# A change to a kernel

A Trainium2 kernel in Tile. Each change is traced through the code before it is run; then its result is given, and at the end why.

## The inputs

From the reference program:

~~~python
D_MODEL = 1024
BATCH = 1
SEQ = 2048
DEPTH = 1
A_HEADS = 8
A_HEAD_DIM = 64
A_WIDTH = A_HEADS * A_HEAD_DIM
DECAY_LORA = 64
ICLR_LORA = 64
DECAY_SCALE = 0.6065306597
GN_EPS = 64e-5
B_HEADS = 8
QK_NOPE_DIM = 64
QK_ROPE_DIM = 32
V_HEAD_DIM = 64
Q_LORA_RANK = 256
KV_LORA_RANK = 128
B_WIDTH = B_HEADS * V_HEAD_DIM
ROPE_THETA = 10000.0
Q_BLOCK = 128
NORM_EPS = 1e-6
N_BRANCHES = 2
SHIFT_COLS = 3 * A_WIDTH + DECAY_LORA + ICLR_LORA
IN_COLS = SHIFT_COLS + A_WIDTH + Q_LORA_RANK + KV_LORA_RANK + QK_ROPE_DIM + B_WIDTH + N_BRANCHES * D_MODEL
kernel_name = 'hybrid_rwkv7_mla_gated_block'
_drawn_inputs = setup_inputs
def setup_inputs(seed: int = 0) -> dict:
    key = jax.random.key(seed)
    ks = jax.random.split(key, 24)
    n = lambda i, shape, s=1.0: s * jax.random.normal(ks[i], shape, jnp.float32)
    x = n(0, (BATCH, SEQ, D_MODEL))
    positions = (jnp.arange(SEQ, dtype=jnp.int32)[None, :]
                 + jax.random.randint(ks[1], (BATCH, 1), 0, 1024, dtype=jnp.int32))
    return {
        'x': x,
        'positions': positions,
        'g_pre': 1.0 + n(2, (D_MODEL,), 0.05),
        'w_in': n(3, (D_MODEL, IN_COLS), D_MODEL ** -0.5),
        'b_gate': n(4, (N_BRANCHES * D_MODEL,), 0.01),
        'mu_shift': jax.random.uniform(ks[5], (SHIFT_COLS,), jnp.float32),
        'w0': n(6, (A_WIDTH,), 0.5),
        'w_decay_up': n(7, (DECAY_LORA, A_WIDTH), 0.1),
        'a0': n(8, (A_WIDTH,), 0.5),
        'w_iclr_up': n(9, (ICLR_LORA, A_WIDTH), 0.5 * ICLR_LORA ** -0.5),
        'k_k': 0.85 + n(10, (A_WIDTH,), 0.05),
        'k_a': 1.0 + n(11, (A_WIDTH,), 0.05),
        'r_k': n(12, (A_HEADS, A_HEAD_DIM), 0.1),
        'gn_gain': 1.0 + n(13, (A_WIDTH,), 0.05),
        'gn_bias': n(14, (A_WIDTH,), 0.01),
        'w_out_a': n(15, (A_WIDTH, D_MODEL), A_WIDTH ** -0.5),
        'g_q': 1.0 + n(16, (Q_LORA_RANK,), 0.05),
        'w_uq': n(17, (Q_LORA_RANK, B_HEADS * (QK_NOPE_DIM + QK_ROPE_DIM)), Q_LORA_RANK ** -0.5),
        'g_kv': 1.0 + n(18, (KV_LORA_RANK,), 0.05),
        'w_ukv': n(19, (KV_LORA_RANK, B_HEADS * (QK_NOPE_DIM + V_HEAD_DIM)), KV_LORA_RANK ** -0.5),
        'w_out_b': n(20, (B_WIDTH, D_MODEL), B_WIDTH ** -0.5),
        'w_o': n(21, (D_MODEL, D_MODEL), D_MODEL ** -0.5),
        'g_post': 1.0 + n(22, (D_MODEL,), 0.05),
    }
def setup_inputs(seed=0):
    import zlib
    import numpy as np
    out = dict(_drawn_inputs(seed))
    spreads = {}
    factors = {'b_gate': 8.0,
     'k_k': 48.352,
     'gn_bias': 64.0,
     'g_q': 8.0,
     'g_kv': 8.0,
     'w0': 3.061,
     'w_decay_up': 6.136,
     'w_iclr_up': 2.937,
     'k_a': 8.0,
     'r_k': 2.729,
     'gn_gain': 8.0}
    for name, (base, spread) in spreads.items():
        noise = np.random.default_rng([zlib.crc32(name.encode()), seed]).standard_normal(out[name].shape)
        drawn = base * np.exp(spread * noise) if base else spread * noise
        out[name] = __import__('jax').numpy.asarray(drawn.astype(out[name].dtype))
    for name, factor in factors.items():
        out[name] = (out[name] * factor).astype(out[name].dtype)
    return out
~~~

## The kernel

This version passes the check below. Parts that the changes do not touch are left out, as marked.

~~~python
import math
from contextlib import ExitStack
import concourse.bass as bass
import concourse.tile as tile
from concourse import mybir
from concourse.masks import make_identity
from concourse._compat import with_exitstack
F32 = mybir.dt.float32
F32R = mybir.dt.float32r
I32 = mybir.dt.int32
BF16 = mybir.dt.bfloat16
AF = mybir.ActivationFunctionType
ALU = mybir.AluOpType
AX = mybir.AxisListType
PSUM = bass.MemoryType.PSUM
DRAM = bass.MemoryType.DRAM
P = 128
D = 1024
KC = D // P
HD = 64
NP = 4
# ... lines 22 to 33 left out
def f32(ap):
    return ap.bitcast(F32)
# ... lines 36 to 49 left out
def hybrid_layer(ctx, tc, x, positions, g_pre, w_in, b_gate, mu_shift, w0, w_decay_up, a0, w_iclr_up, k_k, k_a,
                 r_k, gn_gain, gn_bias, w_out_a, g_q, w_uq, g_kv, w_ukv, w_out_b, w_o, g_post, out, dbg=None):
    nc = tc.nc
    V, A, G, PE = nc.vector, nc.scalar, nc.gpsimd, nc.tensor
    T = x.shape[0]
    NS = T // 512
# ... lines 56 to 67 left out
    mask = const("mask", [P, P], 1.0)
    for r in range(2):
        G.affine_select(out=mask[r * HD:(r + 1) * HD, 0:HD], in_=mask[r * HD:(r + 1) * HD, 0:HD],
                        pattern=[[1, HD]], compare_op=ALU.is_gt, fill=0.0, base=0, channel_multiplier=-1)
        G.affine_select(out=mask[r * HD:(r + 1) * HD, HD:P], in_=mask[r * HD:(r + 1) * HD, HD:P],
                        pattern=[[1, HD]], compare_op=ALU.is_ge, fill=0.0, base=0, channel_multiplier=-1)
    nmask = const("nmask", [P, P], 0.0)
    G.affine_select(out=nmask, in_=nmask, pattern=[[-1, P]], compare_op=ALU.is_ge, fill=-1e30, base=0,
                    channel_multiplier=1)
    nmaskT = const("nmaskT", [P, P], 0.0)
    G.affine_select(out=nmaskT, in_=nmaskT, pattern=[[1, P]], compare_op=ALU.is_ge, fill=-1e30, base=0,
                    channel_multiplier=-1)
# ... lines 80 to 95 left out
    for i in range(NP + 2):
# ... lines 97 to 103 left out
        else:
            for k in (0, 16):
                G.affine_select(out=selw, in_=selw, pattern=[[0, P]], compare_op=ALU.not_equal, fill=1.0,
                                base=-(32 * (i - NP) + 2 + k), channel_multiplier=1)
# ... lines 108 to 110 left out
        G.affine_select(out=nbias, in_=nbias, pattern=[[0, 1]], compare_op=ALU.not_equal, fill=EPS, base=-r,
                        channel_multiplier=1)
# ... lines 113 to 115 left out
        G.affine_select(out=losgn[32 * r:32 * r + 32], in_=losgn[32 * r:32 * r + 32], pattern=[[0, 1]],
                        compare_op=ALU.is_ge, fill=0.0, base=-16, channel_multiplier=1)
    rows = ip.tile([68, P], F32, name="rows")
    at = {}
# ... lines 120 to 124 left out
        at[name] = r0
# ... lines 126 to 130 left out
    with tc.tile_pool(name="ps0", bufs=1, space=PSUM) as ps0:
        pp = ps0.tile([P, 512], F32, name="pp")
# ... lines 133 to 154 left out
    d_ya = {(p, s): dtile(f"d_ya{p}_{s}", [P, 512]) for p in range(NP) for s in range(NS)}
# ... lines 156 to 158 left out
    d_q = [dtile(f"d_q{i}", [2, HD, 32, 32]) for i in range(2)]
    d_lat = {(i, s): dtile(f"d_lat{i}_{s}", [P, 512]) for i in range(3) for s in range(NS)}
    with tc.tile_pool(name="rp", bufs=1) as rp, tc.tile_pool(name="rps", bufs=1, space=PSUM) as rps:
# ... lines 162 to 170 left out
        V.tensor_tensor(ang, posf.unsqueeze(2).to_broadcast(W), ifr.unsqueeze(1).to_broadcast(W), op=ALU.mult)
        parts = []
        rest = ang
        for k, step in enumerate((65536.0, 64.0)):
# ... lines 175 to 186 left out
        def reduce_turns(t):
            V.tensor_scalar(tmp2, t, MAGIC, MAGIC, op0=ALU.add, op1=ALU.subtract)
            V.tensor_tensor(t, t, tmp2, op=ALU.subtract)
        from fractions import Fraction
        inv2pi = Fraction(0.15915494309189533577) + Fraction(-9.839338337591243e-18)
        for pt, step in parts:
            c = (inv2pi * Fraction(step)) % 1
            for lvl in range(4):
# ... lines 195 to 201 left out
                V.tensor_tensor(frac, frac, tmp, op=ALU.add)
        h1 = float(Fraction(int(inv2pi * 2 ** 14), 2 ** 14))
        hpart = rp.tile(W, F32, name="hpart")
        V.tensor_scalar(hpart, rest, MAGIC / 1024.0, MAGIC / 1024.0, op0=ALU.add, op1=ALU.subtract)
        V.tensor_tensor(rest, rest, hpart, op=ALU.subtract)
# ... lines 207 to 209 left out
        for h in (h1, h2, h3):
            V.tensor_scalar(tmp, hpart, h, None, op0=ALU.mult)
            reduce_turns(tmp)
            V.tensor_tensor(frac, frac, tmp, op=ALU.add)
        V.tensor_scalar(tmp, rest, float(inv2pi), None, op0=ALU.mult)
        V.tensor_tensor(frac, frac, tmp, op=ALU.add)
# ... lines 216 to 220 left out
        V.tensor_scalar(tmp, frac, TWO_PI, lim, op0=ALU.mult, op1=ALU.min)
        V.tensor_scalar(tmp, tmp, -lim, None, op0=ALU.max)
        A.activation(sin_t, tmp, AF.Sin)
        V.tensor_scalar(frac, frac, 0.25, None, op0=ALU.add)
        reduce_turns(frac)
        V.tensor_scalar(tmp, frac, TWO_PI, lim, op0=ALU.mult, op1=ALU.min)
# ... lines 227 to 233 left out
        for s in range(NS):
            pr = rps.tile([P, 512], F32, name="pr", tag="pr", bufs=2)
            for i in range(4):
                PE.transpose(pr[:, i * P:(i + 1) * P], cs[:, s * 4 + i, :], ident)
            rt = rp.tile([P, 512], F32, name="rt", tag="rt", bufs=2)
            A.copy(rt, pr)
            nc.sync.dma_start(d_rope[:, s * 512:(s + 1) * 512], rt)
    def load_xT(pool, psp, ptag, s, first):
        XH = [pool.tile([P, 4, 512], F32R, name=f"xh{k}", tag=f"xh{k}", bufs=1) for k in range(2)]
        XL = [pool.tile([P, 4, 512], F32R, name=f"xl{k}", tag=f"xl{k}", bufs=1) for k in range(2)]
        for i in range(4):
# ... lines 245 to 247 left out
            if first:
# ... lines 249 to 251 left out
                G.tensor_scalar(ss, ss, 1.0 / D, EPS, op0=ALU.mult, op1=ALU.add)
                G.tensor_tensor(rstd_all[:, tt:tt + 1], ss, mhalf[:, 0:1], op=ALU.pow)
            V.scalar_tensor_tensor(xt, xt, rstd_all[:, tt:tt + 1], g_rep, op0=ALU.mult, op1=ALU.mult)
            for k in range(2):
                pt = psp.tile([P, 512], F32, name="xps", tag=ptag, bufs=2)
                for c in range(4):
                    PE.transpose(pt[:, c * P:(c + 1) * P], xt[:, (4 * k + c) * P:(4 * k + c + 1) * P], ident)
                pv = pt.rearrange("p (c t) -> p c t", c=4)
                hi = XH[k][:, :, i * P:(i + 1) * P]
                A.copy(hi, pv)
                V.tensor_tensor(XL[k][:, :, i * P:(i + 1) * P], pv, f32(hi), op=ALU.subtract)
        return XH, XL
    def split(hi, lo, src, ehi, elo):
        (ehi.copy if ehi is A else ehi.tensor_copy)(hi, src)
        elo.tensor_tensor(lo, src, f32(hi), op=ALU.subtract)
    def load_w(pool, src, nk, n, elo=None, bufs=3, tag="w", pieces=None):
        res = []
        for k0 in range(0, nk, 4):
            m = min(4, nk - k0)
            raw = pool.tile([P, m, P], F32, name=f"{tag}raw", tag=f"{tag}raw", bufs=2)
            for lo_, n_, ap in (pieces or [(0, n, src)]):
                nc.sync.dma_start(raw[:, :, lo_:lo_ + n_],
# ... lines 274 to 276 left out
            split(wh[:, :, 0:n], wl[:, :, 0:n], raw[:, :, 0:n], A, elo or G)
            res += [(wh[:, c, 0:n], wl[:, c, 0:n]) for c in range(m)]
        return res
    def mm3(ps, pairs):
        n = len(pairs)
        for i, ((lh, ll), (rh, rl)) in enumerate(pairs):
            PE.matmul(ps, lhsT=lh, rhs=rh, start=(i == 0), stop=False)
            PE.matmul(ps, lhsT=lh, rhs=rl, start=False, stop=False)
            PE.matmul(ps, lhsT=ll, rhs=rh, start=False, stop=(i == n - 1))
    def proj(ps, w, X):
        XH, XL = X
        mm3(ps, [(w[c], (XH[c // 4][:, c % 4, :], XL[c // 4][:, c % 4, :])) for c in range(KC)])
    g_rep = cp.tile([P, D], F32, name="g_rep")
    nc.sync.dma_start(g_rep, g_pre.rearrange("(o n) -> o n", o=1).to_broadcast([P, D]))
    with ExitStack() as st:
# ... lines 292 to 312 stand in the diff
            f = sb.tile([P, 512], F32, name="fsh", tag="fsh", bufs=2)
            V.scalar_tensor_tensor(f[:, 1:512], ps[:, 1:512], dcol(OMU, j), mf[:, 0:511], op0=ALU.mult, op1=ALU.add)
            V.scalar_tensor_tensor(f[:, 0:1], ps[:, 0:1], dcol(OMU, j), halo[:, j:j + 1], op0=ALU.mult, op1=ALU.add)
            G.tensor_copy(halo[:, j:j + 1], mf[:, 511:512])
            return f
        def wtile(c0, n=P):
            return load_w(sb, w_in[:, c0:c0 + n], KC, n)
        def pj():
            return pp.tile([P, 512], F32, name="pj", tag="pj", bufs=2)
        Xlast = [None]
        def proj_seg(s):
            X = load_xT(sb, pp, "pj", s, True)
            cols_ = slice(s * 512, (s + 1) * 512)
            ps = pj()
            proj(ps, wtile(1536), X)
            f = shift(ps, 12)
            A.activation(f[0:HD, :], f[0:HD, :], AF.Tanh)
            nc.sync.dma_start(d_wa[s], f)
            yield
            for p in range(NP):
                ps = pj()
                proj(ps, wtile(512 + p * P), X)
                f = shift(ps, 4 + p)
                nc.sync.dma_start(d_f["k", p, s], f)
                yield
            for i, c0 in enumerate((C_CQ, C_CQ + P, C_CKV)):
                ps = pj()
                proj(ps, wtile(c0), X)
                f = sb.tile([P, 512], F32, name="lat", tag="fsh", bufs=2)
                A.copy(f, ps)
                nc.sync.dma_start(d_lat[i, s], f)
                yield
            ps = pj()
            k1 = w_in[:, C_KPE:C_KPE + 32]
            proj(ps[0:HD, :], load_w(sb, None, KC, HD, pieces=[(0, 32, k1), (32, 16, k1[:, 16:32]),
                                                               (48, 16, k1[:, 0:16])]), X)
            rt = sb.tile([P, 512], F32, name="rtab", tag="mf", bufs=2)
            nc.sync.dma_start(rt[0:HD], d_rope[0:HD, cols_])
            ra = sb.tile([P, 512], F32, name="ra", tag="fsh", bufs=2)
            rb = sb.tile([P, 512], F32, name="rb", tag="fsh", bufs=2)
            V.tensor_tensor(ra[0:32], ps[0:32, :], rt[0:32, :], op=ALU.mult)
            V.tensor_tensor(rb[0:32], ps[32:64, :], rt[32:64, :], op=ALU.mult)
            G.tensor_tensor(ra[0:32], ra[0:32], rb[0:32], op=ALU.add)
            kr = [sb.tile([P, 512], F32R, name=f"kr{k}", tag="mf", bufs=2) for k in range(2)]
            split(kr[0][0:32], kr[1][0:32], ra[0:32], G, G)
            for k in range(2):
                G.dma_start(d_kr[:, k, cols_], kr[k][0:32])
            yield
            for p in range(NP):
                for nm, c0, j in (("r", 0, 0), ("v", 1024, 8)):
                    ps = pj()
                    proj(ps, wtile(c0 + p * P), X)
                    f = shift(ps, j + p)
                    nc.sync.dma_start(d_f[nm, p, s], f)
                    yield
            Xlast[0] = X
        def uv_new():
            return sb.tile([P, 2, NP, HD], F32, name="uv", tag="uv", bufs=5)
# ... lines 371 to 384 stand in the diff
                A.activation(sq, kf, AF.Square, scale=col("kk", p))
                PE.matmul(n2[32 * p:32 * p + 32, :], lhsT=s_hd, rhs=sq, start=True, stop=(p >= 2),
# ... lines 387 to 393 stand in the diff
                A.activation(sq, f, AF.Square)
                w = i // 2
                PE.matmul(n2[32 * w:32 * w + 32, :], lhsT=(s_cq, s_kv)[w], rhs=sq, start=False, stop=(i >= 1),
                          skip_group_check=True)
            nr = t_("sqe", 2)
            V.tensor_scalar(nr, n2, nbias[:, 0:1], 1e-24, op0=ALU.add, op1=ALU.max)
            A.activation(nr, nr, AF.Sqrt)
            V.reciprocal(nr, nr)
            nh = sb.tile([P, 256], F32R, name="nh", tag="sqe", bufs=2)
            A.copy(nh, nr)
            Rn = sb.tile([P, 256], F32R, name="Rn", tag="Rn", bufs=1)
            V.scalar_tensor_tensor(Rn, f32(nh), losgn[:, 0:1], nr, op0=ALU.mult, op1=ALU.add)
            yield
            for i in range(3):
                f = lats[i]
                bc = pp.tile([P, 512], F32, name="bc", tag="e", bufs=1)
                PE.matmul(bc[:, 0:256], lhsT=selr[:, NP + (i == 2), :], rhs=Rn, start=True, stop=True)
# ... lines 411 to 414 left out
                G.dma_start((d_cq[s][:, i, :, :] if i < 2 else d_kv[s])[:, :, cs_], lhl)
            hl = [sb.tile([P, 256], F32R, name=f"hl{k}", tag=f"hl{k}", bufs=1) for k in range(2)]
            for k in range(2):
                a_, b_ = slice(k * HD, (k + 1) * HD), slice((1 - k) * HD, (2 - k) * HD)
                G.tensor_copy(hl[k][a_, :], wat[a_, :])
                V.tensor_tensor(hl[k][b_, :], wat[a_, :], f32(hl[k][a_, :]), op=ALU.subtract)
            pcs = E["pcs"]
            for p in range(NP):
                kf, rf, vf = kfs[p], t_("rf", 2), t_("vf", 5)
                for n_, f_ in (("r", rf), ("v", vf)):
                    nc.sync.dma_start(f_, d_f[n_, p, s][:, cs_])
# ... lines 426 to 434 stand in the diff
                G.tensor_scalar(th, th, 0.5, 0.5, op0=ALU.mult, op1=ALU.add)
                cum = t_("cum")
                V.tensor_tensor_scan(cum, scanm.rearrange("p c t -> p (c t)"), th, 0.0, op0=ALU.mult, op1=ALU.add)
                Pt = sb.tile([P, 4, HD + 1], F32, name="Pt", tag="Pt", bufs=1)
                G.memset(Pt[:, :, 0:1], 1.0)
                c4 = cum.rearrange("p (c t) -> p c t", c=4)
                A.activation(Pt[:, :, 1:HD + 1], c4, AF.Exp, scale=-DS)
                Pi = t_("Pi")
                A.activation(Pi, cum, AF.Exp, scale=DS)
                G.tensor_copy(pcs[:, :, p:p + 1], Pt[:, :, HD:HD + 1])
                u = t_("u")
                G.tensor_scalar(u, ta, dcol(HKA, p), dcol(OKA, p), op0=ALU.mult, op1=ALU.add)
                G.tensor_scalar(ta, ta, 0.5, 0.5, op0=ALU.mult, op1=ALU.add)
                rn = pp.tile([P, 512], F32, name="rn", tag="e", bufs=1)
# ... lines 449 to 455 stand in the diff
                V.tensor_tensor(kk, kk, ta, op=ALU.mult)
                V.tensor_tensor(u, u, kf, op=ALU.mult)
                BK = sb.tile([P, 4, P], F32, name="BK", tag="BK", bufs=4)
                lo, hi = slice(0, HD), slice(HD, P)
                V.tensor_tensor(BK[lo, :, 0:HD], v4(kk)[lo], v4(Pi)[lo], op=ALU.mult)
                V.tensor_tensor(BK[hi, :, 0:HD], v4(u)[hi], v4(Pi)[hi], op=ALU.mult)
                G.tensor_tensor(BK[lo, :, HD:P], v4(u)[lo], v4(Pi)[lo], op=ALU.mult)
                G.tensor_tensor(BK[hi, :, HD:P], v4(kk)[hi], v4(Pi)[hi], op=ALU.mult)
# ... lines 464 to 487 stand in the diff
                for c in range(4):
                    PE.transpose(pb[:, c * P:(c + 1) * P], bs[:, c, :], ident)
                BT = sb.tile([P, 4, P], F32, name="BT", tag="BT", bufs=4)
# ... lines 491 to 509 stand in the diff
                    PE.transpose(pv[:, p, :], E["vf"][p][:, i * P:(i + 1) * P], ident)
                for c2 in range(2):
                    for h in range(2):
                        dst = uvs[2 * i + c2][(1 - h) * HD:(2 - h) * HD, h, :, :]
                        src = pv[c2 * HD:(c2 + 1) * HD, :, h * HD:(h + 1) * HD]
                        if h == 0:
# ... lines 516 to 524 stand in the diff
                t3 = tq[:, 0:m * n].rearrange("p (r n) -> p r n", r=m)
# ... lines 526 to 534 stand in the diff
                (nc.sync if k else A).dma_start(dq[1].rearrange("q (i k) n -> q i k n", k=2)[:, :, k, :], Xg[b])
            for h in range(2):
                for j in range(2):
# ... lines 538 to 554 stand in the diff
            for u in range(16):
                for h in range(2):
                    b = h * HD
                    PE.matmul(px[b:b + 32, u, :], lhsT=FT[b + 32:b + 64, u, :], rhs=X[b + 32:b + 64, u, 32:64],
# ... lines 559 to 621 stand in the diff
            pts = [pp.tile([P, 2, 2, P], F32, name="ypt", tag=f"Y{k}", bufs=1) for k in range(2)]
            for i in range(2):
                y = ys[i]
                yf = y.rearrange("p q h d -> p (q h) d")
                m16 = sb.tile([P, 8], F32, name="m16", tag="m16", bufs=2)
# ... lines 627 to 633 stand in the diff
                G.tensor_scalar(v16, v16, 1.0 / HD, GN_EPS, op0=ALU.mult, op1=ALU.add)
                G.tensor_tensor(v16, v16, mhalf[:, 0:8], op=ALU.pow)
                V.tensor_tensor(yf, yf, v16.unsqueeze(2).to_broadcast([P, 8, HD]), op=ALU.mult)
                for p in range(NP):
# ... lines 638 to 702 stand in the diff
    with ExitStack() as st:
        sb = st.enter_context(tc.tile_pool(name="p2", bufs=1))
        pp = st.enter_context(tc.tile_pool(name="p2s", bufs=1, space=PSUM))
        kvl = sb.tile([P, 2, T], F32R, name="kvl")
        for s in range(NS):
            G.dma_start(kvl[:, :, s * 512:(s + 1) * 512], d_kv[s])
        rtab = sb.tile([P, T], F32, name="rtab2")
        nc.sync.dma_start(rtab[HD:P, :], d_rope[HD:P, :])
# ... lines 711 to 715 left out
        G.affine_select(out=k98, in_=k98, pattern=[[0, 1]], compare_op=ALU.is_ge, fill=0.0, base=97,
                        channel_multiplier=-1)
        for i in range(4):
            G.tensor_copy(KH[i][96:128, :], k98[96:128, 0:1].to_broadcast([32, T]))
# ... lines 720 to 729 left out
        osel = sb.tile([P, NS, HD], F32, name="osel")
        G.memset(osel, 1.0)
        for g in range(NS):
            G.memset(osel[:, g, 0:NS], 0.0)
            G.memset(osel[:, g, g:g + 1], 1.0)
        bsel = sb.tile([P, NS, P], F32, name="bsel")
        G.memset(bsel, 0.0)
        for g in range(NS):
            for h in range(2):
                sl = bsel[h * HD:(h + 1) * HD, g, h * HD:(h + 1) * HD]
                G.affine_select(out=sl, in_=sl, pattern=[[0, HD]], compare_op=ALU.not_equal, fill=1.0, base=-g,
# ... lines 741 to 748 left out
        for t in range(NT):
            ps = pp.tile([P, 512], F32, name="pv2", tag="st", bufs=2)
            ts_ = slice(t * P, (t + 1) * P)
            mm3(ps, [((kvl[:, 0, ts_], kvl[:, 1, ts_]), (vh, vl))])
            A.copy(Vt[:, t, :], ps)
        cnt = 0
        for p in range(NP):
# ... lines 756 to 761 left out
            for s in range(NS):
                ps = pp.tile([P, 512], F32, name="pk", tag="m1", bufs=1)
                ss_ = slice(s * 512, (s + 1) * 512)
                mm3(ps, [((kwh, kwl), (kvl[:, 0, ss_], kvl[:, 1, ss_]))])
                for h in range(2):
                    b = slice(h * HD, (h + 1) * HD)
                    A.copy(KH[kb0 + h][0:HD, ss_], ps[b, :])
                    V.tensor_tensor(KL[kb0 + h][0:HD, ss_], ps[b, :], f32(KH[kb0 + h][0:HD, ss_]), op=ALU.subtract)
            qw = []
            for h in range(2):
                hd = 2 * p + h
                qs = w_uq[:, hd * 96:(hd + 1) * 96]
                qw.append(load_w(sb, None, 2, P, bufs=3, tag="wq",
                                 pieces=[(0, 96, qs), (96, 16, qs[:, 80:96]), (112, 16, qs[:, 64:80])]))
            psum_s = pp.tile([P, 512], F32, name="psum_s", tag="sum", bufs=1)
            Ou = sb.tile([P, NS, 512], F32, name="Ou", tag="Ou", bufs=1)
            for g in range(NS):
# ... lines 779 to 782 left out
                gs_ = slice(g * 512, (g + 1) * 512)
                for h in range(2):
                    q_h, q_l = QH[qi0 + h], QL[qi0 + h]
                    kh, kl = KH[kb0 + h], KL[kb0 + h]
                    ps = pp.tile([P, 512], F32, name="pq", tag="m1", bufs=1)
                    mm3(ps, [(qw[h][c], (cqt[:, c, 0, :], cqt[:, c, 1, :])) for c in range(2)])
                    A.copy(q_h[0:HD, :], ps[0:HD, :])
# ... lines 790 to 794 left out
                    G.tensor_tensor(ra[64:96, :], ra[64:96, :], rb[64:96, :], op=ALU.add)
                    split(q_h[64:96, :], q_l[64:96, :], ra[64:96, :], A, G)
                    mx = sb.tile([P, 4, NS], F32, name="mx", tag="mx", bufs=2)
                    for j in range(4):
                        for c in range(g + 1):
                            w = 512 if c < g else (j + 1) * P
                            pm = pp.tile([P, 512], F32, name="pm", tag="mx", bufs=3)
                            PE.matmul(pm[:, 0:w], lhsT=q_h[0:96, j * P:(j + 1) * P], rhs=kh[0:96, c * 512:c * 512 + w],
                                      start=True, stop=True)
                            if c == g:
                                V.tensor_tensor(pm[:, w - P:w], pm[:, w - P:w], nmask, op=ALU.add)
                            V.tensor_reduce(mx[:, j, c:c + 1], pm[:, 0:w], axis=AX.X, op=ALU.max)
# ... lines 807 to 821 left out
                for kb in range(nk):
                    q0 = max(0, kb - 4 * g) * P
# ... lines 824 to 858 left out
    with ExitStack() as st:
        sb = st.enter_context(tc.tile_pool(name="p3", bufs=1))
        pp = st.enter_context(tc.tile_pool(name="p3s", bufs=1, space=PSUM))
        gp_rep = sb.tile([P, D], F32, name="gp_rep")
        nc.sync.dma_start(gp_rep, g_post.rearrange("(o n) -> o n", o=1).to_broadcast([P, D]))
        def pj():
            return pp.tile([P, 512], F32, name="pj3", tag="pj", bufs=2)
        def t_(name, bufs=2):
            return sb.tile([P, 512], F32, name=name, tag=name, bufs=bufs)
        for s in range(NS):
            X = load_xT(sb, pp, "tr", s, False)
            B = []
            for br, c0, dsrc in ((0, C_ZA, d_ya), (1, C_ZB, d_ob)):
                BH = sb.tile([P, NP, 512], F32R, name=f"BH{br}", tag=f"BH{br}", bufs=1)
                BL = sb.tile([P, NP, 512], F32R, name=f"BL{br}", tag=f"BL{br}", bufs=1)
                for p in range(NP):
# ... lines 875 to 878 left out
                    th = t_("th3")
# ... lines 880 to 894 left out
                    po = pp.tile([P, 512], F32, name="py", tag="py", bufs=2)
# ... lines 896 to 904 left out
            for n in range(2):
                ns_ = slice(n * 512, (n + 1) * 512)
                ws = []
                for c in range(KC):
                    raw = sb.tile([P, 512], F32, name="wfr", tag="wfr", bufs=2)
# ... lines 910 to 935 left out
def kernel(**inputs):
# ... lines 937 to 941 left out
    for name in _INS:
# ... lines 943 to 946 left out
        args.append(nc.dram_tensor(f"in_{name}_dram", a.shape, mybir.dt.from_np(a.dtype), kind="ExternalInput").ap())
    args.append(nc.dram_tensor("out_0_dram", (2048, 1024), F32, kind="ExternalOutput").ap())
# ... lines 949 to 952 left out
~~~

## The check

Each version is built for the chip and then run in the instruction-level simulator with its race detector on. The run must end, and the outputs must be finite and agree with the reference within bounds. A version can fail by a data race, a semaphore race, a deadlock, NaN or inf, wrong values, a read of memory that it has not written, or a refusal by the build. The simulator fills memory that was never written with NaN and refuses most reads of bytes that still belong to an earlier tile. Tile gives a tile its slot at its first write; tiles of one tag take their slots in the order in which the code first writes them, while other ready work may be reordered; a deadlock over slots is found when the kernel is built. The race detector takes semaphore waits and drains, with what follows from them, as order. Queue order serves between TensorE's matmuls and transposes, except in the row-tile case below; on another engine it does not order a compute instruction's write after an earlier compute instruction's read, whatever the distance. It also counts as data races, when nothing orders them, two engines on one PSUM bank and 32-partition quadrant, reads included; two matmuls from different row tiles of one tiling mode into one bank and quadrant; and two Pool instructions in which different Q7 cores both read or both write the same 16 partitions, the cores being counted from each operand's start partition. A wait on an engine's compute instruction covers its earlier compute instructions. Most reads of SBUF or PSUM bytes last written under another tensor's name are refused, padding included.

## Change 1, to the kernel above

~~~diff
--- before.py
+++ after.py
@@ -292,21 +292,23 @@
         sb = st.enter_context(tc.tile_pool(name="p1", bufs=1))
         pp = st.enter_context(tc.tile_pool(name="p1s", bufs=1, space=PSUM))
         lora = []
+        lw2 = sb.tile([P, 512], F32R, name="lw2")
         for nm, wsrc, base in (("wd", w_decay_up, 0), ("wa", w_iclr_up, 64)):
             raw = sb.tile([P, 512], F32, name="lraw", tag="fsh", bufs=2)
             for r in range(2):
                 nc.sync.dma_start(raw[r * HD:(r + 1) * HD, :], wsrc)
             w1 = sb.tile([P, 512], F32R, name=f"{nm}1", bufs=1)
-            w2 = sb.tile([P, 512], F32R, name=f"{nm}2", bufs=1)
             G.tensor_copy(w1, raw)
-            G.memset(f32(w2), 0.0)
-            G.tensor_tensor(w2[base:base + HD, :], raw[base:base + HD, :], f32(w1[base:base + HD, :]),
+            G.tensor_tensor(lw2[base:base + HD, :], raw[base:base + HD, :], f32(w1[base:base + HD, :]),
                             op=ALU.subtract)
-            lora.append((w1, w2))
+            lora.append(w1)
         halo = sb.tile([P, 13], F32, name="halo")
         G.memset(halo, 0.0)
-        Xinv = sb.tile([P, 16, HD], F32, name="Xinv")
-        G.memset(Xinv, 0.0)
+        Xinv = [sb.tile([P, 16, HD], F32, name=f"Xinv{i}") for i in range(2)]
+        for i in range(2):
+            G.memset(Xinv[i], 0.0)
+        NZ = 6
+        Zr = sb.tile([P, NZ, 2, NP, P], F32, name="Zr")
         def shift(ps, j):
             mf = sb.tile([P, 512], F32, name="mf", tag="mf", bufs=2)
             A.mul(mf, ps, col("mu", j))
@@ -371,14 +373,14 @@
         def elem(hs, E):
             s, o = hs // 2, (hs % 2) * 256
             cs_ = slice(o, o + 256)
-            wat = sb.tile([P, 256], F32, name="wat", tag="wat", bufs=1)
+            wat = sb.tile([P, 256], F32, name="wat", tag="th", bufs=1)
             nc.sync.dma_start(wat, d_wa[s][:, cs_])
             def t_(name, bufs=1):
                 return sb.tile([P, 256], F32, name=name, tag=name, bufs=bufs)
             n2 = pp.tile([P, 512], F32, name="n2", tag="e", bufs=1)[:, 0:256]
             kfs = []
             for p in range(NP):
-                kf = t_("kf", 5)
+                kf = t_("kf", 4)
                 nc.sync.dma_start(kf, d_f["k", p, s][:, cs_])
                 kfs.append(kf)
                 sq = t_("sqe", 2)
@@ -387,7 +389,7 @@
                           skip_group_check=True)
             lats = []
             for i in range(3):
-                f = t_("late", 3)
+                f = t_(("cum", "Pi", "u")[i])
                 nc.sync.dma_start(f, d_lat[i, s][:, cs_])
                 lats.append(f)
                 sq = t_("sqe", 2)
@@ -426,9 +428,9 @@
                 E["vf"].append(vf)
                 wa = pp.tile([P, 2, 256], F32, name="wa", tag="e", bufs=1)
                 for k in range(2):
-                    w1, w2 = lora[k]
-                    PE.matmul(wa[:, k, :], lhsT=w1[:, p * P:(p + 1) * P], rhs=hl[k], start=True, stop=False)
-                    PE.matmul(wa[:, k, :], lhsT=w2[:, p * P:(p + 1) * P], rhs=hl[k], start=False, stop=True)
+                    PE.matmul(wa[:, k, :], lhsT=lora[k][:, p * P:(p + 1) * P], rhs=hl[k], start=True, stop=False)
+                    a_ = slice(k * HD, (k + 1) * HD)
+                    PE.matmul(wa[:, k, :], lhsT=lw2[a_, p * P:(p + 1) * P], rhs=hl[k][a_, :], start=False, stop=True)
                 th, ta = t_("th"), t_("ta")
                 A.activation(th, wa[:, 0, :], AF.Tanh, scale=0.5, bias=dcol(HW0, p))
                 A.activation(ta, wa[:, 1, :], AF.Tanh, scale=0.5, bias=dcol(HA0, p))
@@ -449,7 +451,9 @@
                 PE.matmul(rn[:, 0:256], lhsT=selr[:, p, :], rhs=Rn, start=True, stop=True)
                 kk = t_("kkn")
                 V.scalar_tensor_tensor(kk, kf, col("kk", p), rn[:, 0:256], op0=ALU.mult, op1=ALU.mult)
-                AR = sb.tile([P, 4, P], F32, name="AR", tag="AR", bufs=8)
+                if p == 0:
+                    E["AR"] = sb.tile([P, NP, 4, P], F32, name="AR", tag="AR", bufs=2)
+                AR = E["AR"][:, p]
                 v4 = lambda t: t.rearrange("p (c t) -> p c t", c=4)
                 V.scalar_tensor_tensor(AR[:, :, 0:HD], v4(kk), -1.0, Pt[:, :, 0:HD], op0=ALU.mult, op1=ALU.mult)
                 V.tensor_tensor(AR[:, :, HD:P], v4(rf), Pt[:, :, 1:HD + 1], op=ALU.mult)
@@ -464,24 +468,39 @@
                 V.scalar_tensor_tensor(rf, rf, col("rk", p), u, op0=ALU.mult, op1=ALU.mult)
                 bo = pp.tile([P, 512], F32, name="bo", tag="e", bufs=1)
                 PE.matmul(bo[:, 0:256], lhsT=blk1, rhs=rf, start=True, stop=True)
-                bv = sb.tile([P, 256], F32, name="bv", tag="bv", bufs=6)
+                bv = sb.tile([P, 256], F32, name="bv", tag="bv", bufs=2)
                 V.tensor_tensor(bv, bo[:, 0:256], vf, op=ALU.mult)
                 G.tensor_scalar(bv, bv, col("gb", p), None, op0=ALU.add)
-                E["AR"].append(AR)
                 E["BK"].append(BK)
-                E["bvb"].append(bv)
+                nc.sync.dma_start(d_ya[p, s][:, cs_], bv)
                 yield
-        def zinv(hs, E, uv0):
-            Zm = sb.tile([P, 2, 16, P], F32, name="Zm", tag="Zm", bufs=1)
+        mb = mask.unsqueeze(1).to_broadcast([P, NP, P])
+        def zm(hs, c):
+            return Zr[:, (4 * hs + c) % NZ]
+        def zblock(hs, E, c):
+            Z = zm(hs, c)
+            for h in range(2):
+                b = slice(h * HD, (h + 1) * HD)
+                pz = pp.tile([P, NP, P], F32, name="pz", tag="z", bufs=2)
+                for p in range(NP):
+                    PE.matmul(pz[:, p, :], lhsT=E["BK"][p][b, c, :], rhs=E["AR"][b, p, c, :], start=True, stop=True)
+                V.tensor_tensor(Z[:, h], pz, mb, op=ALU.mult)
+                for j in range(2):
+                    r = slice(h * HD + 32 * j, h * HD + 32 * j + 32)
+                    q0 = j * 32 + h * 16 + 4 * c
+                    nc.sync.dma_start(d_q[hs % 2][0, q0:q0 + 4].rearrange("u r n -> r u n"),
+                                      Z[r, h, :, 32 * j:32 * j + 32])
+        def gather(hs, E):
+            E["Qg"] = sb.tile([P, 32, 32], F32, name="Qg", tag="Qg", bufs=1)
+            E["Xg"] = sb.tile([P, 16, 32], F32, name="Xg", tag="Xg", bufs=1)
+            dq = d_q[hs % 2]
+            for k in range(2):
+                e = nc.sync if k else A
+                e.dma_start(E["Qg"][k * HD:(k + 1) * HD], dq[0])
+                e.dma_start(E["Xg"][k * HD:(k + 1) * HD], dq[0].rearrange("q (i k) n -> q i k n", k=2)[:, :, k, :])
+        def tokmaj(hs, E):
             E["BT"] = []
-            mb = mask.unsqueeze(1).to_broadcast([P, 4, P])
             for p in range(NP):
-                for h in range(2):
-                    b = slice(h * HD, (h + 1) * HD)
-                    pz = pp.tile([P, 4, P], F32, name="pz", tag="z", bufs=2)
-                    for c in range(4):
-                        PE.matmul(pz[:, c, :], lhsT=E["BK"][p][b, c, :], rhs=E["AR"][p][b, c, :], start=True, stop=True)
-                    V.tensor_tensor(Zm[:, h, 4 * p:4 * p + 4, :], pz, mb, op=ALU.mult)
                 bs = sb.tile([P, 4, P], F32, name="bs", tag="bs", bufs=1)
                 G.tensor_tensor(bs, E["BK"][p], E["pcs"][:, :, p:p + 1].to_broadcast([P, 4, P]), op=ALU.mult)
                 pb = pp.tile([P, 512], F32, name="pb", tag="z", bufs=2)
@@ -491,19 +510,7 @@
                 A.copy(BT.rearrange("p c t -> p (c t)"), pb)
                 E["BT"].append(BT)
                 yield
-            Qg = sb.tile([P, 32, 32], F32, name="Qg", tag="Qg", bufs=1)
-            Xg = sb.tile([P, 16, 32], F32, name="Xg", tag="Xg", bufs=1)
-            dq = d_q[hs % 2]
-            for j in range(2):
-                for h in range(2):
-                    r = slice(h * HD + 32 * j, h * HD + 32 * j + 32)
-                    q = slice(j * 32 + h * 16, j * 32 + h * 16 + 16)
-                    nc.sync.dma_start(dq[0, q].rearrange("u r n -> r u n"), Zm[r, h, :, 32 * j:32 * j + 32])
-            for k in range(2):
-                e = nc.sync if k else A
-                e.dma_start(Qg[k * HD:(k + 1) * HD], dq[0])
-                e.dma_start(Xg[k * HD:(k + 1) * HD], dq[0].rearrange("q (i k) n -> q i k n", k=2)[:, :, k, :])
-            uvs = E["uv"] = [uv0] + [uv_new() for _ in range(3)]
+            uvs = E["uv"] = [uvq[0]] + [uv_new() for _ in range(3)]
             for i in range(2):
                 pv = pp.tile([P, NP, P], F32, name="pv", tag="z", bufs=2)
                 for p in range(NP):
@@ -516,9 +523,9 @@
                             A.copy(dst, src)
                         else:
                             V.tensor_copy(dst, src)
-            yield
-            while fin:
-                yield from gnorm(*fin.pop())
+                yield
+        def invert(hs, E):
+            Qg, Xg = E["Qg"], E["Xg"]
             tq = sb.tile([P, 256], F32, name="tq", tag="tq", bufs=1)
             for s_ in range(1, 31):
                 n, m = 31 - s_, (s_ + 1) // 2
@@ -526,9 +533,10 @@
                 V.tensor_tensor(t3, Xg[:, 0:m, s_:s_ + 1].to_broadcast([P, m, n]),
                                 Qg[:, s_:s_ + 1, s_ + 1:32].to_broadcast([P, m, n]), op=ALU.mult)
                 V.tensor_tensor(Xg[:, 0:m, s_ + 1:32], Xg[:, 0:m, s_ + 1:32], t3, op=ALU.add)
-                if s_ % 10 == 0:
+                if s_ % 5 == 0:
                     yield
-            X = Xinv
+            X = E["X"] = Xinv[hs % 2]
+            dq = d_q[hs % 2]
             for k in range(2):
                 b = slice(k * HD, (k + 1) * HD)
                 G.memset(Xg[b].rearrange("p r n -> p (r n)")[:, k:512:34], 1.0)
@@ -538,17 +546,19 @@
                     r = slice(h * HD + 32 * j, h * HD + 32 * j + 32)
                     q = slice(j * 32 + h * 16, j * 32 + h * 16 + 16)
                     nc.sync.dma_start(X[r, :, 32 * j:32 * j + 32], dq[1, q].rearrange("u r n -> r u n"))
+            yield
+        def merge(hs, E):
+            X = E["X"]
             XT = sb.tile([P, 16, 32], F32, name="XT", tag="XT", bufs=1)
             for h in range(2):
                 V.transpose(XT[h * HD:h * HD + 32], X[h * HD:h * HD + 32, :, 0:32])
-            yield
             pf = pp.tile([P, 16, 32], F32, name="pf", tag="z", bufs=2)
             for u in range(16):
                 for h in range(2):
                     b = h * HD
-                    PE.matmul(pf[b + 32:b + 64, u, :], lhsT=Zm[b:b + 32, h, u, 32:64], rhs=XT[b:b + 32, u, :],
-                              start=True, stop=True)
-            FT = sb.tile([P, 16, 32], F32, name="FT", tag="FT", bufs=1)
+                    PE.matmul(pf[b + 32:b + 64, u, :], lhsT=zm(hs, u // 4)[b:b + 32, h, u % 4, 32:64],
+                              rhs=XT[b:b + 32, u, :], start=True, stop=True)
+            FT = sb.tile([P, 16, 32], F32, name="FT", tag="bs", bufs=1)
             for h in range(2):
                 A.copy(FT[h * HD + 32:h * HD + 64], pf[h * HD + 32:h * HD + 64])
             px = pp.tile([P, 16, 32], F32, name="px", tag="z", bufs=2)
@@ -559,63 +569,55 @@
                               start=True, stop=True)
             for h in range(2):
                 A.copy(X[h * HD:h * HD + 32, :, 32:64], px[h * HD:h * HD + 32])
+            for c in range(4):
+                for h in range(2):
+                    b = slice(h * HD, (h + 1) * HD)
+                    V.tensor_copy(zm(hs, c)[b, h, :, 0:HD], E["AR"][b, :, c, 0:HD])
+        def chunk(hs, E, c, nu):
+            Z, X, uv, pcs = zm(hs, c), E["X"], E["uv"][c], E["pcs"]
+            if c == 0:
+                E["Y"] = [pp.tile([P, 2, NP, HD], F32, name=f"Y{h}", tag=f"Y{h}", bufs=1) for h in range(2)]
+            Y = E["Y"]
+            i, t0 = c // 2, (c % 2) * HD
+            ch = pp.tile([P, 2, NP, HD], F32, name="ch", tag="ch", bufs=1)
             for p in range(NP):
                 for h in range(2):
+                    PE.matmul(ch[h * HD:(h + 1) * HD, 0, p, :], lhsT=Z[:, h, p, 0:HD], rhs=uv[:, h, p, :],
+                              start=True, stop=True)
+            rs = sb.tile([P, NP, HD], F32, name="rs", tag="rs", bufs=1)
+            A.copy(rs, ch[:, 0])
+            for h in range(2):
+                b = slice(h * HD, (h + 1) * HD)
+                for p in range(NP):
+                    PE.matmul(Y[h][t0:t0 + HD, i, p, :], lhsT=E["AR"][b, p, c, HD:P], rhs=uv[b, h, p, :],
+                              start=(p == 0 and i == 0), stop=False, skip_group_check=True)
+            sp = sb.tile([P, NP, HD], F32, name="sp", tag="sp", bufs=1)
+            for h in range(2):
+                b = slice(h * HD, (h + 1) * HD)
+                G.tensor_tensor(sp[b], uv[b, h], pcs[b, c, :].unsqueeze(2).to_broadcast([HD, NP, HD]), op=ALU.mult)
+            for p in range(NP):
+                for h in range(2):
                     b = slice(h * HD, (h + 1) * HD)
-                    V.tensor_copy(Zm[b, h, 4 * p:4 * p + 4, 0:HD], E["AR"][p][b, :, 0:HD])
-            E["Zm"], E["X"] = Zm, X
-            yield
-        def chain(hs, E, nxt):
-            Zm, X, uvs, pcs = E["Zm"], E["X"], E["uv"], E["pcs"]
-            s, o = hs // 2, (hs % 2) * 256
-            Y = [pp.tile([P, 2, NP, HD], F32, name=f"Y{h}", tag=f"Y{h}", bufs=1) for h in range(2)]
-            for c in range(4):
-                uv = uvs[c]
-                i, t0 = c // 2, (c % 2) * HD
-                ch = pp.tile([P, 2, NP, HD], F32, name="ch", tag="ch", bufs=1)
+                    PE.matmul(ch[b, 1, p, :], lhsT=X[b, 4 * c + p, :], rhs=rs[b, p, :], start=True, stop=True)
+            A.copy(uv[0:HD, 0], ch[0:HD, 1])
+            A.copy(uv[HD:P, 1], ch[HD:P, 1])
+            for p in range(NP):
+                for h in range(2):
+                    b = slice(h * HD, (h + 1) * HD)
+                    PE.matmul(ch[b, 0, p, :], lhsT=E["BT"][p][:, c, b], rhs=uv[:, h, p, :], start=True, stop=True)
+            if nu is not None:
+                for h in range(2):
+                    b = slice(h * HD, (h + 1) * HD)
+                    V.tensor_tensor(nu[b, h], ch[b, 0], sp[b], op=ALU.add)
+            for h in range(2):
                 for p in range(NP):
-                    for h in range(2):
-                        PE.matmul(ch[h * HD:(h + 1) * HD, 0, p, :], lhsT=Zm[:, h, 4 * p + c, 0:HD], rhs=uv[:, h, p, :],
-                                  start=True, stop=True)
-                rs = sb.tile([P, NP, HD], F32, name="rs", tag="rs", bufs=1)
-                A.copy(rs, ch[:, 0])
-                for h in range(2):
-                    b = slice(h * HD, (h + 1) * HD)
-                    for p in range(NP):
-                        PE.matmul(Y[h][t0:t0 + HD, i, p, :], lhsT=E["AR"][p][b, c, HD:P], rhs=uv[b, h, p, :],
-                                  start=(p == 0 and i == 0), stop=False, skip_group_check=True)
-                sp = sb.tile([P, NP, HD], F32, name="sp", tag="sp", bufs=1)
-                for h in range(2):
-                    b = slice(h * HD, (h + 1) * HD)
-                    G.tensor_tensor(sp[b], uv[b, h], pcs[b, c, :].unsqueeze(2).to_broadcast([HD, NP, HD]), op=ALU.mult)
-                for p in range(NP):
-                    for h in range(2):
-                        b = slice(h * HD, (h + 1) * HD)
-                        PE.matmul(ch[b, 1, p, :], lhsT=X[b, 4 * p + c, :], rhs=rs[b, p, :], start=True, stop=True)
-                A.copy(uv[0:HD, 0], ch[0:HD, 1])
-                A.copy(uv[HD:P, 1], ch[HD:P, 1])
-                for p in range(NP):
-                    for h in range(2):
-                        b = slice(h * HD, (h + 1) * HD)
-                        PE.matmul(ch[b, 0, p, :], lhsT=E["BT"][p][:, c, b], rhs=uv[:, h, p, :], start=True, stop=True)
-                nu = uvs[c + 1] if c < 3 else nxt
-                if nu is not None:
-                    for h in range(2):
-                        b = slice(h * HD, (h + 1) * HD)
-                        V.tensor_tensor(nu[b, h], ch[b, 0], sp[b], op=ALU.add)
-                for h in range(2):
-                    for p in range(NP):
-                        PE.matmul(Y[h][t0:t0 + HD, i, p, :], lhsT=Zm[:, h, 4 * p + c, HD:P], rhs=uv[:, h, p, :],
-                                  start=False, stop=(p == NP - 1 and c >= 2), skip_group_check=True)
-                yield
-            ys = []
-            for i in range(2):
+                    PE.matmul(Y[h][t0:t0 + HD, i, p, :], lhsT=Z[:, h, p, HD:P], rhs=uv[:, h, p, :],
+                              start=False, stop=(p == NP - 1 and c >= 2), skip_group_check=True)
+            if c % 2:
                 y = sb.tile([P, NP, 2, HD], F32, name="y", tag="y", bufs=2)
                 for h in range(2):
                     A.copy(y[:, :, h, :], Y[h][:, i])
-                ys.append(y)
-            E["ys"] = ys
-            yield
+                E["ys"].append(y)
         def gnorm(hs, E):
             ys = E["ys"]
             s, o = hs // 2, (hs % 2) * 256
@@ -627,7 +629,7 @@
                 V.tensor_reduce(m16, yf, axis=AX.X, op=ALU.add)
                 G.tensor_scalar(m16, m16, 1.0 / HD, None, op0=ALU.mult)
                 V.tensor_tensor(yf, yf, m16.unsqueeze(2).to_broadcast([P, 8, HD]), op=ALU.subtract)
-                y2 = sb.tile([P, 8, HD], F32, name="y2", tag="y2", bufs=1)
+                y2 = sb.tile([P, 8, HD], F32, name="y2", tag="bs", bufs=1)
                 A.activation(y2, yf, AF.Square)
                 v16 = sb.tile([P, 8], F32, name="v16", tag="v16", bufs=2)
                 V.tensor_reduce(v16, y2, axis=AX.X, op=ALU.add)
@@ -638,65 +640,69 @@
                     PE.transpose(pts[p // 2][:, p % 2, i, :], y[:, p].rearrange("p h d -> p (h d)"), ident)
             for p in range(NP):
                 yo = sb.tile([P, 256], F32, name="yo", tag="yo", bufs=2)
+                bv = sb.tile([P, 256], F32, name="bvb", tag="bvb", bufs=2)
+                nc.sync.dma_start(bv, d_ya[p, s][:, o:o + 256])
                 V.scalar_tensor_tensor(yo, pts[p // 2][:, p % 2].rearrange("p i t -> p (i t)"), col("gg", p),
-                                       E["bvb"][p], op0=ALU.mult, op1=ALU.add)
+                                       bv, op0=ALU.mult, op1=ALU.add)
                 nc.sync.dma_start(d_ya[p, s][:, o:o + 256], yo)
             yield
         uvq = [uv_new()]
         for h in range(2):
             G.memset(uvq[0][h * HD:(h + 1) * HD, h], 0.0)
         Es = {}
-        fin = []
+        NH = 2 * NS
         def new_E(hs):
-            Es[hs] = {"AR": [], "bvb": [], "BK": [], "vf": [],
-                      "pcs": sb.tile([P, 4, NP], F32, name="pcs", tag="pcs", bufs=2)}
+            Es[hs] = {"BK": [], "vf": [], "ys": [], "pcs": sb.tile([P, 4, NP], F32, name="pcs", tag="pcs", bufs=2)}
             return Es[hs]
-        def solve(hs):
-            E = Es.pop(hs)
-            yield from zinv(hs, E, uvq[0])
-            if hs + 1 < 2 * NS:
-                uvq[0] = uv_new()
-                nxt = uvq[0]
-            else:
-                nxt = None
-            yield from chain(hs, E, nxt)
-            fin.append((hs, E))
-        NSOLVE = 17
-        def mixer(steps):
-            for ea, eb in steps:
-                if ea is None:
-                    yield from solve(eb)
-                elif eb is None:
-                    yield from elem(ea, new_E(ea))
-                else:
-                    a, b = elem(ea, new_E(ea)), solve(eb)
-                    pat = "abbbbbbbbbbbababababb"
-                    for ch in pat:
-                        if next({"a": a, "b": b}[ch], None) is not None:
-                            pass
-                        yield
-                    for g in (a, b):
-                        for _ in g:
-                            yield
+        def step(k):
+            E, Ep = Es.get(k), Es.pop(k - 1, None)
+            if Ep:
+                uvq[0] = uv_new() if k < NH else None
+            el = elem(k + 1, new_E(k + 1)) if k + 1 < NH else iter(())
+            if E:
+                zblock(k, E, 0)
+                zblock(k, E, 1)
+            if Ep:
+                chunk(k - 1, Ep, 0, Ep["uv"][1])
+            if E:
+                zblock(k, E, 2)
+            yield
+            if Ep:
+                chunk(k - 1, Ep, 1, Ep["uv"][2])
+            if E:
+                zblock(k, E, 3)
+                gather(k, E)
+            next(el, None)
+            yield
+            if Ep:
+                chunk(k - 1, Ep, 2, Ep["uv"][3])
+                chunk(k - 1, Ep, 3, uvq[0])
+            yield
+            inv = invert(k, E) if E else iter(())
+            tm = tokmaj(k, E) if E else iter(())
+            gn = gnorm(k - 1, Ep) if Ep else iter(())
+            for ch in "itietiegtietietii":
+                next({"i": inv, "t": tm, "g": gn, "e": el}[ch], None)
+                yield
+            for g in (tm, gn, el, inv):
+                for _ in g:
+                    yield
+            if E:
+                merge(k, E)
+            yield
         for s in range(NS + 1):
-            if s == 0:
-                steps = []
-            elif s == 1:
-                steps = [(0, None), (1, 0)]
-            else:
-                steps = [(2 * s - 2, 2 * s - 3), (2 * s - 1, 2 * s - 2)]
+            todo = []
+            if s == 1:
+                todo.append(elem(0, new_E(0)))
+            if s >= 1:
+                todo += [step(k) for k in ((0,) if s == 1 else (2 * s - 3, 2 * s - 2))]
             if s == NS:
-                steps.append((None, 2 * NS - 1))
-            streams = []
-            if steps:
-                streams.append((mixer(steps), 40))
+                todo += [step(NH - 1), step(NH)]
             if s < NS:
-                streams.append((proj_seg(s), 17))
-            for g_, _ in streams:
+                todo.append(proj_seg(s))
+            for g_ in todo:
                 for _ in g_:
                     pass
-        for _ in gnorm(*fin.pop()):
-            pass
     if "stop1" in dbg:
         return
     scale = 1.0 / math.sqrt(96.0)
~~~

### Trace

1. Hunks in order.
- a. One `lw2` replaces both `w2`; the memsets go.
- b. `Xinv` doubles; new ring `Zr` [P,6,2,4,128].
- c. `wat` moves to tag "th", `kf` to 4 bufs, `lats` to tags "cum", "Pi", "u".
- d. The second lora matmul contracts 64 rows into `wa` (PSUM tag "e").
- e. `AR` becomes one tile per half-segment, 2 bufs; `bv` goes out to `d_ya`.
- f. `zinv` splits into `zblock`, `gather`, `tokmaj`, `invert`, `merge`; unit index becomes `4*c+p`; `FT` takes tag "bs".
- g. `chain` becomes `chunk`; `y` is copied when c is odd.
- h. `gnorm`: `y2` takes "bs"; `bv` is read back from `d_ya`.
- i. `step(k)` replaces the mixer.

2. `lw2` and `wa`. Rows 0:64 are written for "wd", rows 64:128 for "wa"; `lw2[a_]` reads the half of its k. `hl[k][a_]` holds the high part, the rows the old nonzero half met, so values agree. The two Pool writes start at partitions 0 and 64: disjoint. Do row tiles collide in the `wa` bank? The order is K=128, rows 0:64 (k=0), K=128, rows 64:128 (k=1). `wa` is 2×256×4 = 2048 bytes, one bank, and M=128 covers all four quadrants. So the two new K=64 matmuls are different row tiles of one tiling mode (64 rows by 128 columns) writing one bank and the same quadrants. The Trainium skill, "PSUM — Partial Sum Buffer", states that different row tiles must not use one bank together and that software must synchronise them.

3. Does any wait separate them? Between them stands only `PE.matmul(wa[:, 1, :], lhsT=lora[1]..., rhs=hl[1], start=True)`. Its waits are on Pool and Vector writes of `hl[1]`, which do not follow from the k=0 matmul. The first reader, `A.activation(th, wa[:, 0, :], ...)`, comes after both. Only queue order remains, and the check excludes queue order across row tiles. Whether the full-row matmul in between acts as a bridge is not stated in the check; its wording counts the pair with no condition on distance. In the old code all four matmuls had K=128, so this pair is new. Contrast: `ch[b, 1, p, :]`, `pf` and `px` alternate row tiles but write different quadrants, and `pz` has one tile per h. The `Y[h]` matmuls mix K=64 and K=128, but all K=64 ones into `Y[h]` use the one row tile `b`. The `wa` pair is first met in `elem(0)`, p=0.

4. Retagged tiles, each bufs=1. `wat` is last read in the `hl` loop, before `th` is written; the next `wat` waits on `th` of p=3 of the former `elem`, drained in the former step. `lats[0..2]` are read by the Square and in the loop after the first `yield`, before `cum`, `Pi`, `u` are written in the p loop; no cycle. `kf`: four tiles, released within the same `elem`. Tag "bs": `bs`, `y2`, `FT` are each 2048 bytes and consumed right after their write.

5. `Zr` slots, `(4*hs+c)%6`. k=0 uses 0,1,2,3; k=1 uses 4,5,0,1; k=2 uses 2,3,4,5; k=7 uses 4,5,0,1. In `step(1)`: blocks 0,1 go to slots 4,5; `chunk(0,·,0)` reads slot 0, then `zblock(1,·,2)` overwrites 0; chunk 1 reads slot 1, then block 3 overwrites it; chunks 2,3 read slots 2,3. In `step(2)` slots 2,3 are free, and 4,5 are read before being rewritten. Each `V.tensor_tensor(Z[:, h], ...)` writes a full half, so no unwritten read; `merge(k)` reads only slots of k.

6. Indices. `q0 = j*32+h*16+4*c` with `Z[r, h, :, ...]` gives unit `4c+p`; `invert` reads q = j*32+h*16+u into `X[r, u]`; `merge` uses `zm(hs, u//4)[..., u%4, ...]`; `chunk` uses `X[b, 4*c+p]`. Consistent. The four blocks cover rows 0..63 of `dq[0]` before `gather`. `X[32:64, :, 0:32]` stays at the memset zero in both `Xinv`.

7. Generator counts. `elem` yields 1+4; one `next(el)` early, four "e" in the pattern, though the pattern "itietiegtietietii" has t five times and `tokmaj` six yields: the drain loop finishes it. `invert` yields 6+1; "i" appears seven times. Does `elem(k+1)` overwrite what `tokmaj(k)` needs? `BK` 4 bufs: each "e" for p follows "t" for p (t,e,t,e,t,e,t,e), and all zblocks precede. `vf` 5 bufs: tiles of k+1, p=1 need the slot of k, p=0, freed only by the `pv` transposes, which are the fifth and sixth t, written after all four e.

8. Following `vf`. `vf(k+1,1)` load waits for the `pv` transposes of i=0 and i=1. These need `E["vf"]` of k, `ident`, and a "z" slot. Tag "z" order: `pb` 0..3, `pv` 0, 1; `pb` needs `bs`, in tag order bs0, bs1, y2, y2, bs2, bs3; none needs `elem(k+1)`. The `pv` copies write `uvs`, step 9. Since ready work may be reordered, no cycle forms through data. `BT` 4 bufs are freed by chunks of k-1, all written earlier.

9. `uv`, 5 bufs. `step(0)`: U0, then U1..U3. `step(1)`: U4 is written in chunk 3, fifth slot; U0..U3 are released after their chunks; `tokmaj(1)` takes U5..U7. `uvq[0]` is read lazily, after the reassignment, so `uvs[0]` is U4. In `step(8)` the `nu` of chunk 3 is None. Closed by count.

10. `AR` and `pcs`, 2 bufs. In step k the live ones are k-1, k, k+1. Both for k+1 are first written at p=0 of `elem`, after chunks 2,3 of k-1, the last readers. With s=1: `elem(0)`, `step(0)` runs `elem(1)` on segment 0; s=2 runs steps 1,2 with `elem(2)`, `elem(3)` on segment 1, projected at s=1; s=4 runs 5..8, `elem(7)` in step 6.

11. `Y` and `y`. Start only at p=0, i=0 for quadrants 0-1 (c=0) and 2-3 (c=1), as before. The copy at c=1 reads `Y[h][:, 0]` mid-group; later matmuls into the tile follow a cross-engine wait. `pts` share tags "Y0"/"Y1": written after chunk 3 and read before the next `Y`. `y` two per step, freed by `gnorm`.

12. `d_ya` round trip: `bv` written in `elem(hs)`, read in `gnorm(hs)`, overwritten by `yo`, which depends on that read. Same tile name; `dtile` is defined in lines left out.

13. Space per partition, KiB: `Zr` +24, `Zm` −16, `Xinv` +4, `lw2` −2, `wat` −1, `kf` −1, `late` −3, `bv` −4, `bvb` +2, `FT` −2, `y2` −2: net −1. PSUM tags: pj 2, e, z 2, Y0, Y1, ch: 8 banks, unchanged.

14. Weighing. Slots, indices and space close. One fault stays open: the two K=64 matmuls from row tiles 0 and 64 into the single `wa` bank, with no semaphore wait between them, met in the first `elem` on every schedule. The doubt is whether the K=128 matmul between them counts as order. The forecast is a data race on PSUM; a pass is the runner-up, a slot deadlock on `vf` a distant third.

Verdict before the run: it fails with a data race (chance of passing: 30 in 100).

### Result

The version failed with a data race.

~~~text
PsumBankConflict: PSUM bank conflict (core 0): PE WRITE(wa_1438) and the earlier PE WRITE(wa_1438) both use PSUM bank 2, partitions 0-31, and nothing orders them: the earlier instruction is PE instruction #499 and engine PE is only synchronized with PE instructions through #491. PSUM collision: two Tensor Engine matmuls from different row tiles (stationary operands at SBUF partitions 0 and 64, tiling mode 64x128) write the same PSUM bank quadrant (partitions 0-127 and 0-127) without ordering. The PE array runs different row tiles of one tiling mode concurrently; on trn2 this is NRT error 1004 (PSUM_COLLISION) at 4 or more fp32 columns per matmul and silently wrong sums at 1-2 columns.
Prior Instruction I-1440 :  PE Matmult out=[dt.float32@wa_1438_set:[[512, 128], [1, 256]]] in=[dt.float32r@hl0_1428_set:[[256, 64], [1, 256]], dt.float32r@lw2_498_set:[[512, 64], [1, 128]]] start_tensor_calc=False stop_tensor_calc=True tile_size=(64, 128) tile_position=(0, 0) 
Current Instruction I-1442 :  PE Matmult out=[dt.float32@wa_1438_set+256:[[512, 128], [1, 256]]] in=[dt.float32r@hl1_1429_set+16384:[[256, 64], [1, 256]], dt.float32r@lw2_498_set+32768:[[512, 64], [1, 128]]] start_tensor_calc=False stop_tensor_calc=True tile_size=(64, 128) tile_position=(64, 0)  update:S[PE_49]+=6
~~~

## Trying a fix

Steps 2 and 3 found it. Prior I-1440 at tile_position (0, 0) and current I-1442 at (64, 0) are the two `lw2` matmuls into `wa_1438`, PSUM bank 2. PE #499 is the earlier one; the known waits reach only #491, so the matmul between them orders nothing.

~~~diff
--- before.py
+++ after.py
@@ -427,12 +427,11 @@
                     nc.sync.dma_start(f_, d_f[n_, p, s][:, cs_])
                 E["vf"].append(vf)
-                wa = pp.tile([P, 2, 256], F32, name="wa", tag="e", bufs=1)
-                for k in range(2):
-                    PE.matmul(wa[:, k, :], lhsT=lora[k][:, p * P:(p + 1) * P], rhs=hl[k], start=True, stop=False)
+                th, ta = t_("th"), t_("ta")
+                for k, (dst, b0) in enumerate(((th, HW0), (ta, HA0))):
+                    wa = pp.tile([P, 512], F32, name="wa", tag="e", bufs=1)[:, 0:256]
+                    PE.matmul(wa, lhsT=lora[k][:, p * P:(p + 1) * P], rhs=hl[k], start=True, stop=False)
                     a_ = slice(k * HD, (k + 1) * HD)
-                    PE.matmul(wa[:, k, :], lhsT=lw2[a_, p * P:(p + 1) * P], rhs=hl[k][a_, :], start=False, stop=True)
-                th, ta = t_("th"), t_("ta")
-                A.activation(th, wa[:, 0, :], AF.Tanh, scale=0.5, bias=dcol(HW0, p))
-                A.activation(ta, wa[:, 1, :], AF.Tanh, scale=0.5, bias=dcol(HA0, p))
+                    PE.matmul(wa, lhsT=lw2[a_, p * P:(p + 1) * P], rhs=hl[k][a_, :], start=False, stop=True)
+                    A.activation(dst, wa, AF.Tanh, scale=0.5, bias=dcol(b0, p))
                 G.tensor_scalar(th, th, 0.5, 0.5, op0=ALU.mult, op1=ALU.add)
                 cum = t_("cum")
~~~

Each k now has its own `wa` in tag "e" with bufs=1. The k=1 tile waits for the Tanh that reads the k=0 tile, and that Tanh waits for the row-tile-0 matmul, so the pair is ordered by semaphores. The slot stays one bank, and `lw2` and the products stay as they are. Each `wa` is read before the next tile of the tag, so no slot cycle arises. The risk is a later race or wrong value that the early stop hid. Chance of passing: 77 in 100.

The patched version passed the check.

The run confirms that two `wa` tiles, with the Tanh of k=0 read between them, order the row tiles by semaphores; the patched version was not run on a chip. It cures the fault and keeps the single `lw2`. The k=1 matmuls now wait for the first Tanh, since both tiles share the one slot of tag "e"; before, they followed the k=0 matmuls in the queue and both Tanh came after them.

## Why change 1 failed

The rule stands in the Trainium skill, "PSUM — Partial Sum Buffer": different row tiles must not use one bank at once, and software has to synchronise them.

Before the change each branch had a zero-filled `w2` and contracted over all 128 rows, so all four matmuls were full-row and queue order served.

That page reports error 1004 at 4 or more fp32 columns, and these write 256; whether the pair overlaps across the middle matmul is not run.

The trace in hindsight. Steps 2 and 3 decided it. The result settles the doubt of steps 3 and 14: the K=128 matmul in between is no bridge. The `vf` deadlock of steps 7, 8 and 14 is absent, since the patched version keeps those lines and passes.

Step 7's counts hold: the pattern has i seven times, t five times and e four times, the fifth t comes after the fourth e, and the drain loop runs the sixth t. Step 8's order "bs0, bs1, y2, y2, bs2, bs3" holds too: g comes after the second t and before the third. Step 12 rested on the left-out `dtile`.

To carry over. When a change cuts a matmul's contraction to a partition slice of 64 or 32 rows, list the other matmuls of that tiling mode that write the same PSUM bank and quadrant. Two of them from different row tiles need a wait or an explicit drain between them, or outputs in separate banks or quadrants; a full-row matmul queued between them did not count as order here.
